# A change to a kernel

A Trainium2 kernel in raw Bass. Each change is traced through the code before it is run; then its result is given, and at the end why.

## The inputs

From the reference program:

~~~python
D_MODEL = 2048
BATCH = 1
SEQ = 256
DEPTH = 1
GRID_W = 64
CTX_LEN = 256
EPS = 1e-6
M_HEADS = 8
M_HEAD_DIM = 128
M_WIDTH = M_HEADS * M_HEAD_DIM
M_CHUNK = 128
CONV_K = 5
F_BIAS_LO = 3.0
F_BIAS_HI = 6.0
A_HEADS = 8
A_HALF_DIM = 64
A_V_DIM = 2 * A_HALF_DIM
A_WIDTH = A_HEADS * A_V_DIM
Q_BLOCK = 128
ROPE_BASE = 10000.0
P_HEADS = 8
N_KEYS = 128
N_EXPERTS = N_KEYS * N_KEYS
P_KEY_DIM = 256
P_TOPK = 16
TOKEN_BLOCK = 128
IN_SIZES = (M_WIDTH, M_WIDTH, M_WIDTH, M_WIDTH, 4 * M_HEADS, A_WIDTH, A_WIDTH, A_WIDTH, D_MODEL, D_MODEL)
P_IN = sum(IN_SIZES)
GATE_OFFSET = 4 * M_WIDTH
DEPTH_2 = 2
GLA_HEADS = 4
GLA_DK = D_MODEL // 16
GLA_DV = D_MODEL // 8
GLA_LOWRANK = 16
GLA_TAU = 16.0
GLA_CHUNK = 64
FOX_HEADS = 8
FOX_DH = D_MODEL // 16
FOX_W = FOX_HEADS * FOX_DH
FOX_BLOCK = 128
S5_WIDTH = D_MODEL
S5_GROUP_CH = 16
S5_GROUPS = S5_WIDTH // S5_GROUP_CH
S5_STATE = 64
N_EVEN = (DEPTH_2 + 1) // 2
N_ODD = DEPTH_2 // 2
AB_IN = sum(AB_SIZES)
def setup_inputs(seed=0):
    out = dict(first_inputs(seed))
    for name, value in second_inputs(seed + 1).items():
        if name != "x":
            out[name + "_2"] = value
    return out
def setup_inputs(seed=0):
    import zlib
    import numpy as np
    out = dict(_drawn_inputs(seed))
    spreads = {}
    factors = {'norm1_w': 8.0,
     'conv_b': 8.0,
     'm_norm_w': 8.0,
     'lambdas': 5.681,
     'a_norm_w': 8.0,
     'norm2_w': 8.0,
     'w_pq': 2.993,
     'expert_u': 3.36,
     'expert_v': 2.983,
     'ab_norm_g_2': 6.401,
     'gla_alpha_b_2': 37.712,
     'gla_head_g_2': 47.542,
     'fox_f_b_2': 5.645,
     'c_norm_g_2': 47.564,
     's5_lambda_re_2': 64.0,
     's5_lambda_im_2': 41.736,
     's5_log_step_2': 44.0,
     's5_b_re_2': 58.272,
     's5_b_im_2': 58.856,
     's5_c_re_2': 58.496,
     's5_c_im_2': 58.936,
     'glu_b_2': 64.0,
     'final_norm_g_2': 31.779}
    for name, (base, spread) in spreads.items():
        noise = np.random.default_rng([zlib.crc32(name.encode()), seed]).standard_normal(out[name].shape)
        drawn = base * np.exp(spread * noise) if base else spread * noise
        out[name] = jnp.asarray(drawn.astype(out[name].dtype))
    for name, factor in factors.items():
        out[name] = (out[name] * factor).astype(out[name].dtype)
    return out
~~~

## The kernel

This version passes the check below. Parts that the changes do not touch are left out, as marked.

~~~python
import math
from contextlib import ExitStack, contextmanager
import numpy as np
import concourse.bass as bass
from concourse import mybir
F32 = mybir.dt.float32
U32 = mybir.dt.uint32
F32R = mybir.dt.float32r
ALU = mybir.AluOpType
ACT = mybir.ActivationFunctionType
AX = mybir.AxisListType
P = 128
D = 2048
KT = D // P
# ... lines 15 to 18 left out
RING = 4
UNIT = 2048
LAM_INIT = 0.8 - 0.6 * math.exp(-0.3 * 0)
class Stages:
    def __init__(self, nc):
        self.nc = nc
        self.before = None
# ... lines 26 to 28 left out
        def sem(name):
            mine.append(stack.enter_context(self.nc.semaphore(name)))
            return mine[-1]
# ... lines 32 to 40 left out
        self.before = (stack, mine)
class Chain:
    def __init__(self, eng, sem):
        self.eng, self.sem, self.n, self.turn = eng, sem, 0, 0
# ... lines 45 to 48 left out
def loop(eng, n, body):
    if n == 1:
        body(0)
        return
    with eng.Fori(0, n) as i:
        body(i)
# ... lines 55 to 58 left out
def stream_buffers(sb, name, stack, slots=SLOTS):
    return [sb(f"{name}_ring", [P, slots, HALF], stack), sb(f"{name}_top", [P, PARTS, HALF], stack), sb(f"{name}_rest", [P, PARTS, HALF], stack)]
# ... lines 61 to 63 left out
    def __init__(self, nc, sem, name, source, high, low):
        self.nc, self.source, self.high, self.low = nc, source, high, low
        self.high_done, self.low_done = sem(f"{name}_high_done"), sem(f"{name}_low_done")
# ... lines 67 to 81 left out
    def sp_step(self, sp, h):
        pass
# ... lines 84 to 87 left out
    def act_step(self, act, u):
        pass
# ... lines 90 to 96 left out
    def __init__(self, nc, name, source, high, low):
        self.given = (nc, name, source, high, low)
# ... lines 99 to 101 left out
        for seg in segments:
# ... lines 103 to 111 left out
def stream(st, nc, name, w, segments, buffers, banks, hooks=None, small=()):
    units = 0
    for seg in segments:
        seg["at"] = units
        units += seg["n"] * (1 if seg["kind"] == "fm" else 4)
    ring, top, rest = buffers
    slots = ring.shape[1]
# ... lines 119 to 121 left out
    with st.stage() as (block, sem):
        unit_in = [sem(f"{name}_unit_in{s}") for s in range(slots)]
        topped, split_done, units_used = sem(f"{name}_topped"), sem(f"{name}_split_done"), sem(f"{name}_units_used")
        small_in, chain = sem(f"{name}_small_in"), sem(f"{name}_chain")
        for n, seg in enumerate(segments):
            seg["free"] = sem(f"{name}_free{n}")
        hooks.units_used = units_used
        hooks.bind(sem, segments)
        def tiles_of(seg):
            return seg["tiles"] if seg["kind"] == "tm" else 1
# ... lines 132 to 141 left out
        def _(pe):
# ... lines 143 to 146 left out
            for seg in segments:
                u0, ready, free = seg["at"], seg.get("ready"), seg["free"]
# ... lines 149 to 154 left out
                if seg["kind"] == "fm":
                    def body(i, seg=seg, u0=u0, ready=ready, bank_free=bank_free):
                        for s in range(RING):
                            bank_free(pe, i, s)
                            parts = 2 if seg.get("halves") else 1
                            for k in range(KT):
                                part = (2 * s + k // 8) % PARTS
                                if k % 8 == 0:
                                    pe.wait_ge(split_done, i * (2 * RING) + (2 * u0 + 2 * s + k // 8 + 1))
                                if k % 4 == 0 and ready:
                                    ready(pe, k // 4)
                                half, j = divmod(k, KT // parts)
                                n = seg["cols"] // parts
                                for m, (a, b) in enumerate(TERMS):
                                    weights = (top, rest)[a][:, part, (k % 8) * P:(k % 8 + 1) * P]
                                    mm = nc.tensor.matmul(banks[s][:, half * n:(half + 1) * n], fast(weights), fast(seg["rhs"](b, k)),
                                                          start=(j == 0 and m == 0), stop=(j == KT // parts - 1 and m == 2))
                                if k % 8 == 7:
                                    mm.then_inc(units_used, 1)
                    loop(pe, seg["n"] // RING, body)
                    seg["fills"] = seg["n"]
                else:
                    tiles = seg["tiles"]
                    per_body = RING // tiles
                    def body(i, seg=seg, u0=u0, ready=ready, bank_free=bank_free, tiles=tiles, per_body=per_body):
                        for c in range(per_body):
                            for g in range(8):
                                pe.wait_ge(split_done, i * (8 * per_body) + (2 * u0 + 8 * c + g + 1))
                                if g % 2 == 0 and ready:
                                    ready(pe, g // 2)
                                for t in range(tiles):
# ... lines 186 to 207 stand in the diff
        def emptied_at(engine):
            at = {}
            for seg in segments:
                if seg.get("on", "scalar") == engine:
                    for n in range(seg["n"]):
                        at[seg["at"] + (n if seg["kind"] == "fm" else 4 * n + 3)] = (seg, n)
            return at
        def empty(eng, u, seg, n, link):
            eng.wait_ge(units_used, 2 * u + 2)
            if seg["kind"] == "fm":
                seg["evac"](eng, n, banks[n % RING][:, 0:seg["cols"]], link).then_inc(seg["free"], 1)
            else:
                for t in range(seg["tiles"]):
                    bank = banks[(n * seg["tiles"] + t) % RING]
                    seg["evac"](eng, n, t, bank[:, :]).then_inc(seg["free"], 1)
        @block.scalar
        def _(act):
            done = [0]
# ... lines 226 to 234 left out
                act.sem_inc(seg["free"], RING)
# ... lines 236 to 248 left out
        def _(dve):
            done = [0]
# ... lines 251 to 258 left out
                dve.sem_inc(seg["free"], RING)
# ... lines 260 to 264 left out
            for u in range(units):
                for _ in range(2):
                    if done[0] < halves:
# ... lines 268 to 271 left out
        if hooks.uses_gp:
            block.gpsimd(hooks.gp)
# ... lines 274 to 285 stand in the diff
        gain = sb("mod_gain", [P, KT, 2])
        c2 = sb("mod_c", [P, KT, 2])
# ... lines 288 to 290 left out
        bg = sb("gate_b", [32, 1])
        gain_done = sem("mod_gain_done")
# ... lines 293 to 299 stand in the diff
        @block.sync
        def _(sp):
            sp.dma_start(c2[:, :, :], t["c2"]).then_inc(small_in, 16)
            sp.dma_start(w1[:, :], t["norm1_w"]).then_inc(small_in, 16)
            sp.dma_start(bm[:, :], t["b_mod"][:, 0:32]).then_inc(small_in, 16)
            sp.dma_start(wg[:, :, :], t["w_gate"]).then_inc(small_in, 16)
            sp.dma_start(bg[:, :], t["b_gate"]).then_inc(small_in, 16)
            sp.dma_start(hT[:, :, CTX:], t["x"]).then_inc(x_in, 16)
            sp.dma_start(hT[:, :, 0:CTX], t["ctx"]).then_inc(x_in, 16)
# ... lines 309 to 328 stand in the diff
                    nc.scalar.activation(hT[:, k, cols], hT[:, k, cols], ACT.Identity, scale=gain[:, k, s:s + 1], bias=modc[:, k, s:s + 1]).then_inc(h_done, 1)
            act.wait_ge(gates_done, 1)
# ... lines 331 to 358 stand in the diff
                    mm = nc.tensor.matmul(banks[6][0:32, :], fast(wg_parts[a][:, k, :]), fast(parts[b][:, k, :]),
                                          start=(k == 0 and m == 0), stop=(k == KT - 1 and m == 2))
            mm.then_inc(gates_done, 1)
# ... lines 362 to 398 stand in the diff
                dve.wait_ge(h_done, 2 * k + 2)
                nc.vector.tensor_copy(fast(parts[0][:, k, :]), hT[:, k, :]).then_inc(split_done, 1)
# ... lines 401 to 409 stand in the diff
    def bind(self, sem):
        self.summed, self.zeroed, self.row_done = sem(f"mod_summed{self.base}"), sem(f"mod_zeroed{self.base}"), sem(f"mod_row_done{self.base}")
        self.multiplied, self.picked = sem(f"mod_multiplied{self.base}"), sem(f"mod_picked{self.base}")
    def loads(self, gp):
        self.nc.gpsimd.memset(self.acc, 0.0).then_inc(self.zeroed, 1)
        for n in range(self.count):
# ... lines 416 to 420 left out
    def add_row(self, dve):
# ... lines 422 to 429 left out
        self.nc.vector.scalar_tensor_tensor(out=self.acc[:, g, :], in0=self.rows[:, n % 2, :], scalar=self.c_silu[:, k, 0:1],
                                            in1=self.acc[:, g, :], op0=ALU.mult, op1=ALU.add).then_inc(self.summed, 1)
    def sum_partitions(self, pe, banks):
        pe.wait_ge(self.summed, self.count)
        for n in range(self.count // 4):
            if n >= 4:
                pe.wait_ge(self.multiplied, n - 3)
            self.nc.tensor.matmul(banks[4 + n % 4][:, :], self.con["ones"], self.acc[:, n // 4, (n % 4) * 512:(n % 4 + 1) * 512], start=True, stop=True).then_inc(self.row_done, 1)
    def pick(self, dve, banks, n):
        out = self.product[:, n % 2, :].rearrange("p (f c) -> p f c", c=P)
        dve.wait_ge(self.row_done, n + 1)
# ... lines 441 to 476 stand in the diff
    with ExitStack() as own:
# ... lines 478 to 506 stand in the diff
            return own.enter_context(nc.sbuf_tensor(name, shape, F32))
        g32 = b["gate_rows"]
# ... lines 509 to 525 left out
        picked, abs_in = sem("gates_picked"), sem("gate_abs_in")
        logs, a_done, cols_done, cols_out = sem("gate_logs"), sem("gate_a_done"), sem("gate_cols_done"), sem("gate_cols_out")
        chain, achain, gchain = sem("gate_chain"), sem("gate_act_chain"), sem("rope_chain")
# ... lines 529 to 539 left out
                mm = nc.tensor.matmul(banks[1 + j][0:8, :], con["ident"][0:32, 8 * j:8 * j + 8], g32[:, :], start=True, stop=True)
# ... lines 541 to 551 left out
                    nc.tensor.matmul(banks[0][:, (4 * d + j) * 8:(4 * d + j) * 8 + 8], a[:, d, j * P:(j + 1) * P], con["ident"][0:8, 0:8], start=True, stop=True)
# ... lines 553 to 555 left out
                    mm = nc.tensor.matmul(banks[0][:, 64 + (2 * d + j) * 8:64 + (2 * d + j) * 8 + 8], em[:, d, j * P:(j + 1) * P], con["ident"][0:8, 0:8], start=True, stop=True)
# ... lines 557 to 610 left out
            nc.vector.tensor_tensor(g["rows"][:, :, :], cum[:, :, CTX:], top[:, :, CTX:], ALU.subtract).then_inc(a_done, 1)
# ... lines 612 to 628 left out
def mlstm(st, nc, t, banks, b, g, hm, con):
    with ExitStack() as own, st.stage() as (block, sem):
        def sb(name, shape):
            return own.enter_context(nc.sbuf_tensor(name, shape, F32))
# ... lines 633 to 637 left out
        part = sb("ml_part", [P, 2, P])
        small_in, scores, bent = sem("ml_small_in"), sem("ml_scores"), sem("ml_masked_done")
        exps, weighted, values, out_done = sem("ml_exps"), sem("ml_weighted"), sem("ml_values"), sem("ml_out_done")
        chain = sem("ml_chain")
# ... lines 642 to 657 left out
                nc.tensor.matmul(G(h)[:, :], sel[:, h, :], g["rows"][:, :, :].rearrange("p d t -> p (d t)"), start=True, stop=True).then_inc(scores, 1)
# ... lines 659 to 705 left out
                link(nc.vector.tensor_tensor(den[:, :], den[:, :], g["cols"][:, 64 + h:96:8], ALU.max))
# ... lines 707 to 724 left out
def differential_attention(st, nc, t, banks, b, oa, con):
    with ExitStack() as own, st.stage() as (block, sem):
        def sb(name, shape):
            return own.enter_context(nc.sbuf_tensor(name, shape, F32))
# ... lines 729 to 734 left out
        sums = sb("da_sums", [P, 2, 2])
        pT = sb("da_probs_t", [P, 2, 512])
        small_in, scores, maxed, exps = sem("da_small_in"), sem("da_scores"), sem("da_maxed"), sem("da_exps")
        mixed, turned, turned_out, values, out_done = sem("da_mixed"), sem("da_turned"), sem("da_turned_out"), sem("da_values"), sem("da_out_done")
        lam_sum, lam_exp, chain = sem("da_lam_sum"), sem("da_lam_exp"), sem("da_chain")
# ... lines 740 to 759 left out
                    mm = nc.tensor.transpose(banks[4 + n % 2][:, j * P:(j + 1) * P], probs[:, n % 2, 0, j * P:(j + 1) * P], con["ident"])
# ... lines 761 to 832 left out
def turn_to_columns(pe, nc, banks, first_bank, parts, con, ready, turned, emptied):
    for n in range(len(parts) // 4):
# ... lines 835 to 838 left out
            mm = nc.tensor.transpose(banks[first_bank + n % 2][:, j * P:(j + 1) * P], parts[4 * n + j], con["ident"])
        mm.then_inc(turned, 1)
def mixer_heads_out(st, nc, t, banks, hm, z, oa, yT, con):
    with ExitStack() as own, st.stage() as (block, sem):
        def sb(name, shape):
            return own.enter_context(nc.sbuf_tensor(name, shape, F32))
        wm = sb("mo_wm", [P, H * P])
        wa = sb("mo_wa", [P, P])
# ... lines 847 to 853 stand in the diff
        def _(sp):
            sp.dma_start(wm[:, :], t["m_norm_w"]).then_inc(small_in, 16)
            sp.dma_start(wa[:, :], t["a_norm_w"]).then_inc(small_in, 16)
        @block.scalar
# ... lines 858 to 863 stand in the diff
                act.wait_ge(turned, n + 1)
                nc.scalar.activation(yT[:, 2 * n:2 * n + 2, :], banks[n % 2][:, :].rearrange("p (f t) -> p f t", f=2), ACT.Copy).then_inc(emptied, 1)
        @block.vector
        def _(dve):
            link = Chain(dve, chain)
            for s in range(2):
                dve.wait_ge(squared, s + 1)
# ... lines 871 to 875 left out
            dve.wait_ge(small_in, 32)
            flat = hm[:, :, :, :].rearrange("p i h d -> p (i h) d")
# ... lines 878 to 883 stand in the diff
            link = Chain(gp, gchain)
            gp.wait_ge(small_in, 32)
# ... lines 886 to 888 left out
            link(nc.gpsimd.tensor_tensor(flat, flat, ms[:, 1, :].unsqueeze(2).broadcast_to([P, IT * H, P]), ALU.mult))
            nc.gpsimd.tensor_tensor(flat, flat, wa[:, :].unsqueeze(1).broadcast_to([P, IT * H, P]), ALU.mult).then_inc(d_done, 1)
        @block.tensor
        def _(pe):
            parts = [src[s][:, i, f, :] for s in range(2) for f in range(H) for i in range(IT)]
# ... lines 894 to 899 left out
def norm_columns(st, nc, name, banks, src, dst, gain_src, con, gain_of=None, shift=None):
    with ExitStack() as own, st.stage() as (block, sem):
        def sb(nm, shape):
            return own.enter_context(nc.sbuf_tensor(f"{name}_{nm}", shape, F32))
        squares = sb("squares", [P, KT, T])
        rstd = sb("rstd", [P, T])
        gain = sb("gain", [P, KT])
        w_in, squared, summed, mean_done = sem(f"{name}_gain_in"), sem(f"{name}_squared"), sem(f"{name}_summed"), sem(f"{name}_mean_done")
        root_done, chain, scaled, done = sem(f"{name}_root_done"), sem(f"{name}_chain"), sem(f"{name}_scaled"), sem(f"{name}_done")
# ... lines 909 to 927 left out
                mm = nc.tensor.matmul(banks[0][:, 0:T], con["ones"], squares[:, k, :], start=(k == 0), stop=(k == KT - 1))
# ... lines 929 to 944 left out
TOPK = 16
# ... lines 946 to 950 left out
        turned, emptied = sem("ps_turned"), sem("ps_emptied")
# ... lines 952 to 978 left out
def peer_experts(st, nc, t, banks, h2tm, scores, idxs, gates, con, xT, g2):
    SLOTS = 8
# ... lines 981 to 983 left out
    def sb(name, shape, dt=F32):
        return own.enter_context(nc.sbuf_tensor(name, shape, dt))
# ... lines 986 to 1002 left out
    pick = sb("se_pick", [P, 2, TOPK])
# ... lines 1004 to 1008 left out
        iota_in, chain, selected, exp_in, exp_out = sem("se_iota_in"), sem("se_chain"), sem("se_selected"), sem("se_exp_in"), sem("se_exp_out")
# ... lines 1010 to 1120 left out
                    nc.scalar.activation(diag[:, e % 4, :], con["ident"], ACT.Copy, scale=wts[:, tile, e:e + 1]).then_inc(diag_done, 1)
# ... lines 1122 to 1154 left out
        out_done, turned, emptied = sem("po_out"), sem("po_turned"), sem("po_emptied")
# ... lines 1156 to 1179 left out
        def sb(name, shape):
            return own.enter_context(nc.sbuf_tensor(name, shape, F32))
# ... lines 1182 to 1190 left out
        ones = sb("gl_ones", [P, T])
        small_in, low_done, low_out, ups, chain, achain = sem("gl_small_in"), sem("gl_low_done"), sem("gl_low_out"), sem("gl_ups"), sem("gl_chain"), sem("gl_achain")
# ... lines 1193 to 1242 left out
        def sb(name, shape):
            return own.enter_context(nc.sbuf_tensor(name, shape, F32))
# ... lines 1245 to 1250 left out
        at = sb("ga_at", [P, 2, G, T])
# ... lines 1252 to 1254 left out
        chain, gchain, at_done, values, inner = sem("ga_chain"), sem("ga_gchain"), sem("ga_at_done"), sem("ga_values"), sem("ga_inner")
# ... lines 1256 to 1372 left out
        def sb(name, shape):
            return own.enter_context(nc.sbuf_tensor(name, shape, F32))
# ... lines 1375 to 1380 left out
        sums = sb("fx_sums", [P, 2])
        pT = sb("fx_pt", [P, 2, T])
        small_in, scores, maxed, exps, normed = sem("fx_small_in"), sem("fx_scores_done"), sem("fx_maxed"), sem("fx_exps"), sem("fx_normed")
        turned, turned_out, values, out_done, rows_done, chain = sem("fx_turned"), sem("fx_turned_out"), sem("fx_values"), sem("fx_out_done"), sem("fx_rows_done"), sem("fx_chain")
# ... lines 1385 to 1409 left out
                    mm = nc.tensor.transpose(banks[2 + n % 2][:, j * P:(j + 1) * P], s[:, n % 2, j * P:(j + 1) * P], con["ident"])
# ... lines 1411 to 1475 left out
        def sb(name, shape):
            return own.enter_context(nc.sbuf_tensor(name, shape, F32))
# ... lines 1478 to 1480 left out
        small_in, squared, mean_done, root_done = sem("ao_small_in"), sem("ao_squared"), sem("ao_mean_done"), sem("ao_root_done")
        g_done, f_done, chain, turned, emptied = sem("ao_g_done"), sem("ao_f_done"), sem("ao_chain"), sem("ao_turned"), sem("ao_emptied")
        o3 = og[:, :, :, :].rearrange("p i g d -> p (i g) d")
        rows = og[:, :, :, :].rearrange("p i g d -> p i (g d)")
# ... lines 1485 to 1526 left out
        def sb(name, shape, stack=own):
            return stack.enter_context(nc.sbuf_tensor(name, shape, F32))
# ... lines 1529 to 1537 left out
                dict(kind="tm", n=4, tiles=2, lhs=lambda s, k, i: parts[s][:, k, i * P:(i + 1) * P],
                     evac=lambda act, c, tile, psum: nc.scalar.activation(v[:, tile, bass.ds(c * 512, 512)], psum, ACT.Copy)),
                dict(kind="tm", n=4, tiles=2, lhs=lambda s, k, i: parts[s][:, k, i * P:(i + 1) * P],
                     evac=lambda act, c, tile, psum: nc.scalar.activation(gates[:, tile, bass.ds(c * 512, 512)], psum, ACT.Silu)),
# ... lines 1542 to 1564 left out
        def sb(name, shape):
            return own.enter_context(nc.sbuf_tensor("sp_" + name, shape, F32))
# ... lines 1567 to 1572 left out
        small_in, chain, step_done, arg_done, mag_done, trig_done = sem("sp_small_in"), sem("sp_chain"), sem("sp_step"), sem("sp_arg"), sem("sp_mag"), sem("sp_trig")
# ... lines 1574 to 1654 left out
        def sb(name, shape):
            return own.enter_context(nc.sbuf_tensor("ss_" + name, shape, F32))
# ... lines 1657 to 1672 left out
        d_in, cleared, zeroed, chain, gchain = sem("ss_d_in"), sem("ss_cleared"), sem("ss_zeroed"), sem("ss_chain"), sem("ss_gchain")
        gt_done, turned, g_out = sem("ss_gt_done"), sem("ss_turned"), sem("ss_g_out")
        h_done, within, m_out = sem("ss_h_done"), sem("ss_within"), sem("ss_m_out")
        stacked, driven, x_in = sem("ss_stacked"), sem("ss_driven"), sem("ss_x_in")
        scanned, y_done, z_out, d_done = sem("ss_scanned"), sem("ss_y_done"), sem("ss_z_out"), sem("ss_d_done")
# ... lines 1678 to 1720 left out
                        mm = nc.tensor.transpose(banks[n % 2][:, j * P:(j + 1) * P], gt[:, 2 * n + j // 2, j % 2, :, :].rearrange("p s c -> p (s c)"), con["ident"])
# ... lines 1722 to 1873 left out
    def __init__(self, nc, ug, parts, sig, out):
        super().__init__(nc, "glu", ug, *parts)
        self.nc, self.ug, self.sig, self.out = nc, ug, sig, out
# ... lines 1877 to 1895 left out
        def sb(name, shape, stack=own):
            return stack.enter_context(nc.sbuf_tensor(name, shape, F32))
# ... lines 1898 to 1981 left out
class BranchChain(Hooks):
    uses_gp = True
    def __init__(self, nc, t, yT, y, sums, banks, gates, total, m, xT):
        self.nc, self.t, self.yT, self.y_parts, self.sums, self.banks, self.xT = nc, t, yT, y, sums, banks, xT
        self.gates, self.total, self.m = gates, total, m
# ... lines 1987 to 1995 left out
    def sp_step(self, sp, h):
        if h == 2 * (2 * KT + 8):
            sp.wait_ge(self.sums.row_done, self.sums.count // 4)
            sp.dma_start(self.xT[:, :, :], self.t["x"]).then_inc(self.x_in, 16)
    def act_step(self, act, u):
        if u in (4, 8, 12, 16):
            self.y.cast(act, u // 4 - 1)
# ... lines 2003 to 2029 left out
def first_mixer(st, nc, t, banks, con, xT, modc2, c_silu):
    with ExitStack() as own:
        def sb(name, shape, stack=own):
            return stack.enter_context(nc.sbuf_tensor(name, shape, F32))
        gate_rows = sb("gate_rows", [32, 512])
# ... lines 2035 to 2037 left out
        with ExitStack() as s1:
# ... lines 2039 to 2046 stand in the diff
        yT = k_cols[:, 0:8, :].rearrange("p a (b t) -> p (a b) t", b=2)
        with ExitStack() as s1:
# ... lines 2049 to 2056 stand in the diff
        hm = sb("h_m", [P, IT, H, P], att)
        oa = sb("o_a", [P, IT, H, P], att)
# ... lines 2059 to 2062 left out
        with ExitStack() as s2:
            buffers = stream_buffers(sb, "b", s2)
            hx = m = [part[:, :, CTX:] for part in h]
# ... lines 2066 to 2075 stand in the diff
            def mix_out(dve, f, psum, link):
                return nc.vector.scalar_tensor_tensor(out=xT[:, f, :], in0=psum, scalar=modc2[:, f:f + 1], in1=xT[:, f, :], op0=ALU.mult, op1=ALU.add)
            stream(st, nc, "mix", t["w_mix"], [
                dict(kind="fm", n=32, cols=T, rhs=lambda s, k: hx[s][:, k, :], evac=gate_out),
# ... lines 2080 to 2086 stand in the diff
            return stack.enter_context(nc.sbuf_tensor(name, shape, dt))
        idxs = sb("peer_idx", [P, IT, P], dt=U32)
# ... lines 2089 to 2091 left out
        with ExitStack() as s1:
# ... lines 2093 to 2095 left out
            with ExitStack() as s2:
                parts = (sb("h2_top", [P, KT, T], s2), sb("h2_rest", [P, KT, T], s2))
# ... lines 2098 to 2101 left out
def program(nc, t, out):
    with ExitStack() as ctx:
# ... lines 2104 to 2108 left out
        modc2 = ctx.enter_context(nc.sbuf_tensor("modc2", [P, 64], F32))
        xT = ctx.enter_context(nc.sbuf_tensor("xT", [P, KT, T], F32))
        c_silu = ctx.enter_context(nc.sbuf_tensor("c_silu", [P, KT, 2], F32))
# ... lines 2112 to 2133 left out
def layout(i):
# ... lines 2135 to 2138 left out
    at = np.cumsum([0] + sizes)
    w, bi = i["w_in"][0], i["b_in"][0]
    part = lambda a, n: a[..., at[n]:at[n + 1]]
    o["c2"] = np.stack([columns(i["c"][0]), columns(i["c_ctx"])], -1)
    o["norm1_w"] = columns(i["norm1_w"][0])
    o["b_mod"] = columns(i["b_mod"][0])
    o["w_mod"] = i["w_mod"][0]
    o["x"] = fm(i["x"][0])
    o["ctx"] = fm(i["ctx"][0])
# ... lines 2148 to 2154 stand in the diff
    o["conv_b"] = columns(i["conv_b"][0])
    o["lambdas"] = np.broadcast_to(i["lambdas"][0][None], (P, 4, 64))
    o["m_norm_w"] = np.broadcast_to(i["m_norm_w"][0].reshape(1, MW), (P, MW))
    o["a_norm_w"] = np.broadcast_to(i["a_norm_w"][0].reshape(1, P), (P, P))
    o["b_in_gates"] = np.concatenate([columns(part(bi, n)) for n in (ga, gb)], 1)
    o["w_mix"] = np.concatenate([tiles_fm(part(w, n)) for n in (ga, gb)]
# ... lines 2161 to 2205 left out
~~~

## The check

Each version is built for the chip and then run in the instruction-level simulator with its race detector on. The run must end, and the outputs must be finite and agree with the reference within bounds. A version can fail by a data race, a semaphore race, a deadlock, NaN or inf, wrong values, a read of memory that it has not written, or a refusal by the build. The simulator fills memory that was never written with NaN and refuses most reads of bytes that still belong to an earlier tile.

## Change 1, to the kernel above

~~~diff
--- before.py
+++ after.py
@@ -186,22 +186,15 @@
                                     bank = banks[c * tiles + t]
                                     if g == 0:
                                         bank_free(pe, i, c * tiles + t)
-                                        if seg.get("bias") is not None:
-                                            chunk = i * per_body + c
-                                            nc.tensor.matmul(bank[:, :], seg["pick"](chunk), seg["bias"], start=True, stop=False)
                                     for k in range(2):
                                         for m, (a, b) in enumerate(TERMS):
                                             weights = (top, rest)[b][:, g % PARTS, k * 512:(k + 1) * 512]
                                             mm = nc.tensor.matmul(
                                                 bank[:, :], fast(seg["lhs"](a, 2 * g + k, t)), fast(weights),
-                                                start=(g == 0 and k == 0 and m == 0 and seg.get("bias") is None),
+                                                start=(g == 0 and k == 0 and m == 0),
                                                 stop=(g == 7 and k == 1 and m == 2))
                                 mm.then_inc(units_used, 1)
-                    if seg.get("bias") is not None:
-                        for i in range(seg["n"] // per_body):
-                            body(i)
-                    else:
-                        loop(pe, seg["n"] // per_body, body)
+                    loop(pe, seg["n"] // per_body, body)
                     seg["fills"] = seg["n"] * tiles
                 before = seg
             hooks.pe_end(pe)
@@ -274,12 +267,13 @@
 H = 8
 MW = 1024
 CTX = 256
-def first_gates_and_modulation(st, nc, t, hT, parts, ring, acc, banks, modc, c_silu, gate_rows, con):
+def first_gates_and_modulation(st, nc, t, hT, parts, ring, banks, modc, c_silu, gate_rows, con):
     with ExitStack() as own, st.stage() as (block, sem):
         def sb(name, shape):
             return own.enter_context(nc.sbuf_tensor(name, shape, F32))
         squares = sb("mod_squares", [P, KT, 512])
-        rows = sb("mod_rows", [2, UNIT])
+        rows = sb("mod_rows", [P, 2, 512])
+        c_wide = sb("mod_c_wide", [P, KT, 32])
         rstd = sb("mod_rstd", [P, 512])
         w1 = sb("mod_w1", [P, KT])
         bm = sb("mod_b", [P, 32])
@@ -293,7 +287,7 @@
         h_done, gates_done, gates_out = sem("mod_h_done"), sem("gates_done"), sem("gates_out")
         small_in, x_in = sem("mod_small_in"), sem("mod_x_in")
         unit_in = [sem(f"mod_unit_in{s}") for s in range(RING)]
-        units_used, acc_used, acc_columns = sem("mod_units_used"), sem("mod_acc_used"), sem("mod_acc_columns")
+        units_used, wide_zeroed = sem("mod_units_used"), sem("mod_wide_zeroed")
         squared, summed = sem("mod_squared"), sem("mod_summed")
         silu_done, rows_done, turned = sem("mod_silu_done"), sem("mod_rows_done"), sem("mod_turned")
         mean_done, root_done, chain = sem("mod_mean_done"), sem("mod_root_done"), sem("mod_chain")
@@ -309,20 +303,22 @@
             for u in range(2 * KT):
                 k, g = divmod(u, 2)
                 if u >= RING:
-                    sp.wait_ge(*((units_used, k - 1) if g else (acc_used, 2 * (k - 1))))
+                    sp.wait_ge(units_used, u - RING + 1)
                 sp.dma_start(ring[:, u % RING, :], t["w_mod"][k * P:(k + 1) * P, g * UNIT:(g + 1) * UNIT]).then_inc(unit_in[u % RING], 16)
         @block.scalar
         def _(act):
             act.wait_ge(small_in, 80)
             nc.scalar.activation(c_silu[:, :, :], c2[:, :, :], ACT.Silu).then_inc(silu_done, 1)
+            act.wait_ge(wide_zeroed, 1)
+            nc.scalar.activation(c_wide[:, :, 0:2], c2[:, :, :], ACT.Silu).then_inc(silu_done, 1)
             act.wait_ge(x_in, 32)
             for q in range(4):
                 nc.scalar.activation(squares[:, 4 * q:4 * q + 4, :], hT[:, 4 * q:4 * q + 4, :], ACT.Square).then_inc(squared, 1)
             act.wait_ge(mean_done, 1)
             nc.scalar.activation(rstd[:, :], rstd[:, :], ACT.Sqrt).then_inc(root_done, 1)
-            act.wait_ge(units_used, KT)
-            for b in range(4):
-                nc.scalar.activation(rows[:, b * 512:(b + 1) * 512], banks[b][0:2, :], ACT.Copy).then_inc(rows_done, 1)
+            act.wait_ge(units_used, 2 * KT)
+            for g in range(2):
+                nc.scalar.activation(rows[:, g, :], banks[g][:, :], ACT.Copy).then_inc(rows_done, 1)
             act.wait_ge(gain_done, 1)
             for k in range(KT):
                 for s, cols in enumerate((slice(CTX, 512), slice(0, CTX))):
@@ -331,28 +327,25 @@
             nc.scalar.activation(gate_rows[:, :], banks[6][0:32, :], ACT.Identity, bias=bg[:, 0:1]).then_inc(gates_out, 1)
         @block.tensor
         def _(pe):
-            pe.wait_ge(silu_done, 1)
-            for k in range(KT):
-                u = 2 * k + 1
+            pe.wait_ge(silu_done, 2)
+            for u in range(2 * KT):
+                k, g = divmod(u, 2)
                 pe.wait_ge(unit_in[u % RING], 16 * (u // RING + 1))
                 for b in range(4):
-                    mm = nc.tensor.matmul(banks[b][0:2, :], c_silu[:, k, :], ring[:, u % RING, b * 512:(b + 1) * 512],
+                    mm = nc.tensor.matmul(banks[g][32 * b:32 * b + 32, :], c_wide[:, k, :], ring[:, u % RING, b * 512:(b + 1) * 512],
                                           start=(k == 0), stop=(k == KT - 1))
                 mm.then_inc(units_used, 1)
-                if 3 <= k < 7:
-                    pe.wait_ge(squared, k - 2)
-                    for j in range(4 * (k - 3), 4 * (k - 3) + 4):
+                if 8 <= u < 12:
+                    pe.wait_ge(squared, u - 7)
+                    for j in range(4 * (u - 8), 4 * (u - 8) + 4):
                         mm = nc.tensor.matmul(banks[4][:, :], con["ones"], squares[:, j, :], start=(j == 0), stop=(j == KT - 1))
-                    if k == 6:
+                    if u == 11:
                         mm.then_inc(summed, 1)
-            pe.wait_ge(acc_used, 2 * KT)
-            for f in range(KT):
-                for s in range(2):
-                    nc.tensor.matmul(banks[5][:, 2 * f + s:2 * f + s + 1], acc[:, s, f * P:(f + 1) * P], con["ones"][:, 0:1], start=True, stop=True)
-            pe.wait_ge(rows_done, 4)
-            for f in range(KT):
-                mm = nc.tensor.matmul(banks[5][:, 2 * (KT + f):2 * (KT + f) + 2], rows[:, f * P:(f + 1) * P], con["ident"][0:2, 0:2], start=True, stop=True)
-            mm.then_inc(turned, 1)
+            for g in range(2):
+                pe.wait_ge(rows_done, g + 1)
+                for i in range(4):
+                    mm = nc.tensor.transpose(banks[2 + g][:, i * P:(i + 1) * P], rows[:, g, i * P:(i + 1) * P], con["ident"])
+                mm.then_inc(turned, 1)
             for k in range(KT):
                 pe.wait_ge(split_done, 2 * k + 4)
                 for m, (a, b) in enumerate(((0, 0), (0, 1), (1, 0))):
@@ -362,37 +355,22 @@
         @block.vector
         def _(dve):
             link = Chain(dve, chain)
-            def add_rows(k):
-                u = 2 * k
-                dve.wait_ge(unit_in[u % RING], 16 * (u // RING + 1))
-                for s in range(2):
-                    if k == 0:
-                        nc.vector.tensor_scalar(acc[:, s, :], ring[:, u % RING, :], c_silu[:, k, s:s + 1], None, ALU.mult).then_inc(acc_used, 1)
-                    else:
-                        dve.wait_ge(acc_used, 2 * k - 1 + s)
-                        nc.vector.scalar_tensor_tensor(out=acc[:, s, :], in0=ring[:, u % RING, :], scalar=c_silu[:, k, s:s + 1], in1=acc[:, s, :],
-                                                       op0=ALU.mult, op1=ALU.add).then_inc(acc_used, 1)
-            dve.wait_ge(silu_done, 1)
-            for k in range(8):
-                add_rows(k)
+            nc.vector.memset(c_wide[:, :, :], 0.0).then_inc(wide_zeroed, 1)
             dve.wait_ge(small_in, 80)
             nc.vector.tensor_copy(fast(wg_parts[0][:, :, :]), wg[:, :, :]).then_inc(split_done, 1)
             dve.wait_ge(split_done, 1)
             nc.vector.tensor_tensor(fast(wg_parts[1][:, :, :]), wg[:, :, :], wg_parts[0][:, :, :], ALU.subtract).then_inc(split_done, 1)
-            add_rows(8)
             dve.wait_ge(summed, 1)
             nc.vector.tensor_scalar(rstd[:, :], banks[4][:, :], 1.0 / D, EPS, ALU.mult, ALU.add).then_inc(mean_done, 1)
-            add_rows(9)
             dve.wait_ge(root_done, 1)
             link(nc.vector.reciprocal(rstd[:, :], rstd[:, :]))
-            for k in range(10, KT):
-                add_rows(k)
-                if k < 14:
-                    q = k - 10
-                    link(nc.vector.tensor_tensor(hT[:, 4 * q:4 * q + 4, :], hT[:, 4 * q:4 * q + 4, :], rstd[:, :].unsqueeze(1).broadcast_to([P, 4, 512]), ALU.mult))
-            dve.wait_ge(turned, 1)
-            link(nc.vector.tensor_tensor(modc[:, 0:32, :], banks[5][:, 0:64].rearrange("p (f s) -> p f s", s=2),
-                                         bm[:, :].unsqueeze(2).broadcast_to([P, 32, 2]), ALU.add))
+            for q in range(4):
+                link(nc.vector.tensor_tensor(hT[:, 4 * q:4 * q + 4, :], hT[:, 4 * q:4 * q + 4, :], rstd[:, :].unsqueeze(1).broadcast_to([P, 4, 512]), ALU.mult))
+            for g in range(2):
+                dve.wait_ge(turned, g + 1)
+                link(nc.vector.tensor_tensor(modc[:, 16 * g:16 * g + 16, :].rearrange("p (j i) r -> p j i r", i=4),
+                                             banks[2 + g][:, :].rearrange("p (i j r) -> p j i r", i=4, r=32)[:, :, :, 0:2],
+                                             bm[:, 16 * g:16 * g + 16].rearrange("p (j i) -> p j i", i=4).unsqueeze(3).broadcast_to([P, 4, 4, 2]), ALU.add))
             nc.vector.scalar_tensor_tensor(out=gain[:, :, :], in0=modc[:, 16:32, :], scalar=1.0,
                                            in1=w1[:, :].unsqueeze(2).broadcast_to([P, KT, 2]), op0=ALU.add, op1=ALU.mult).then_inc(gain_done, 1)
             for k in range(KT):
@@ -401,9 +379,9 @@
                 dve.wait_ge(split_done, 2 * k + 3)
                 nc.vector.tensor_tensor(fast(parts[1][:, k, :]), hT[:, k, :], parts[0][:, k, :], ALU.subtract).then_inc(split_done, 1)
 class ModulationSums:
-    def __init__(self, nc, t, con, groups, base, rows, acc, c_silu, modc2, first, bias, product):
+    def __init__(self, nc, t, con, groups, base, rows, acc, c_silu, modc2, first, found, product):
         self.nc, self.t, self.con, self.rows_in, self.groups, self.base = nc, t, con, con["mod_rows_in"], groups, base
-        self.rows, self.acc, self.c_silu, self.bias, self.product = rows, acc, c_silu, bias, product
+        self.rows, self.acc, self.c_silu, self.found, self.product = rows, acc, c_silu, found, product
         self.count = KT * len(groups)
         self.cols = modc2[:, first * KT:(first + len(groups)) * KT]
         self.n = 0
@@ -441,36 +419,44 @@
         self.nc.vector.tensor_tensor(out, banks[4 + n % 4][:, :].rearrange("p (f c) -> p f c", c=P),
                                      self.con["ident"].unsqueeze(1).broadcast_to([P, 4, P]), ALU.mult).then_inc(self.multiplied, 1)
         dve.wait_ge(self.multiplied, n + 1)
-        self.nc.vector.reduce_sum(self.cols[:, 4 * n:4 * n + 4], out, axis=AX.X).then_inc(self.picked, 1)
+        self.nc.vector.reduce_sum(self.found[:, 4 * n:4 * n + 4], out, axis=AX.X).then_inc(self.picked, 1)
     def add_bias(self, dve):
         dve.wait_ge(self.picked, self.count // 4)
-        self.nc.vector.tensor_tensor(self.cols, self.cols, self.bias[:, :], ALU.add).then_inc(self.picked, 1)
+        self.nc.vector.tensor_tensor(self.cols, self.cols, self.found, ALU.add).then_inc(self.picked, 1)
     def done(self, eng):
         eng.wait_ge(self.picked, self.count // 4 + 1)
 class FirstChain(Hooks):
     uses_gp = True
-    def __init__(self, nc, sums, ones_of_v, banks):
-        self.nc, self.sums, self.ones_of_v, self.banks = nc, sums, ones_of_v, banks
+    def __init__(self, nc, t, sums, ones_of_v, brow, banks):
+        self.nc, self.t, self.sums, self.ones_of_v, self.brow, self.banks = nc, t, sums, ones_of_v, brow, banks
     def bind(self, sem, segments):
         self.sums.bind(sem)
-        self.ones_set = sem("v_ones_set")
+        self.ones_set, self.bias_in = sem("v_ones_set"), [sem("in_bias_in0"), sem("in_bias_in1")]
+        self.v_free, self.z_free = segments[2]["free"], segments[3]["free"]
+    def sp_step(self, sp, h):
+        c, at = divmod(h + 2 - 2 * 2 * KT, 8)
+        if at == 0 and 0 <= c < 6:
+            if 2 <= c < 6:
+                sp.wait_ge(self.v_free, RING + 4 * (c - 1))
+            sp.dma_start(self.brow[:, c % 2, :], self.t["b_in_rows"][c]).then_inc(self.bias_in[c % 2], 16)
     def gp(self, gp):
         self.sums.loads(gp)
         gp.wait_ge(self.sums.row_done, self.sums.count // 4)
         self.nc.gpsimd.memset(self.ones_of_v, 1.0).then_inc(self.ones_set, 1)
         gp.wait_ge(self.ones_set, 1)
-    def act_step(self, act, u):
-        if u == 2 * KT:
-            act.wait_ge(self.sums.row_done, self.sums.count // 4)
     def dve_step(self, dve, u):
+        if u >= 2 * KT and (u + 2) % 4 == 0:
+            c = (u - 2 * KT) // 4
+            dve.wait_ge(self.bias_in[c % 2], 16 * (c // 2 + 1))
         if u < 2 * KT:
             self.sums.add_row(dve)
         if u == 2 * KT - 1:
             for n in range(4):
                 self.sums.pick(dve, self.banks, n)
-        elif 2 * KT <= u < 2 * KT + 4:
-            self.sums.pick(dve, self.banks, u - 2 * KT + 4)
-        elif u == 2 * KT + 4:
+        elif 2 * KT <= u < 2 * KT + 2:
+            self.sums.pick(dve, self.banks, 2 * (u - 2 * KT) + 4)
+            self.sums.pick(dve, self.banks, 2 * (u - 2 * KT) + 5)
+        elif u == 2 * KT + 2:
             self.sums.add_bias(dve)
             self.sums.done(dve)
 def first_projection(st, nc, t, hp, buffers, banks, c_silu, acc, rows, modc2, b, con):
@@ -478,29 +464,28 @@
         def sb(name, shape):
             return own.enter_context(nc.sbuf_tensor(name, shape, F32))
         bias = sb("in_bias", [P, 32])
-        brow = sb("in_brow", [6, 512])
-        mbias = sb("in_mod_bias", [P, 2 * KT])
-        product = b["gate_g"]
+        brow = sb("in_brow", [P, 2, 512])
+        found = rows[:, 1, 0:2 * KT]
+        product = rows[:, 0, 0:1024].rearrange("p (s n) -> p s n", s=2)
         def columns(dst, base):
             def evac(act, f, psum, link):
                 return nc.scalar.activation(one(dst, f + base[0]), psum, ACT.Identity, bias=bias[:, f + base[1]:f + base[1] + 1])
             return evac
-        def v_out(act, c, tile, psum):
-            return nc.scalar.activation(b["v"][:, tile, c * 4:c * 4 + 4, 0:P], psum.rearrange("p (h d) -> p h d", d=P), ACT.Copy)
-        def z_out(act, c, tile, psum):
-            return nc.scalar.activation(b["z"][:, tile, c * 512:c * 512 + 512], psum, ACT.Sigmoid)
-        def row(first):
-            return lambda c: con["ident"][0:6, c + first:c + first + 1].broadcast_to([6, P])
-        sums = ModulationSums(nc, t, con, (2, 3), 0, rows, acc, c_silu, modc2, 0, mbias, product)
+        def v_out(dve, c, tile, psum):
+            return nc.vector.tensor_tensor(b["v"][:, tile, c * 4:c * 4 + 4, 0:P], psum.rearrange("p (h d) -> p h d", d=P),
+                                           brow[:, c % 2, :].rearrange("p (h d) -> p h d", d=P), ALU.add)
+        def z_out(dve, c, tile, psum):
+            return nc.vector.tensor_tensor(b["z"][:, tile, c * 512:c * 512 + 512], psum, brow[:, c % 2, :], ALU.add)
+        sums = ModulationSums(nc, t, con, (2, 3), 0, rows, acc, c_silu, modc2, 0, found, product)
         tokens = lambda s, k: hp[:, s, k, CTX:]
         rows_of = lambda first: lambda s, k, i: hp[:, s, k, first + i * P:first + (i + 1) * P]
         stream(st, nc, "in", t["w_in"], [
             dict(kind="fm", n=16, cols=T, rhs=tokens, evac=columns(b["q"], (0, 0))),
             dict(kind="fm", n=16, cols=512, rhs=lambda s, k: hp[:, s, k, :], evac=columns(b["k"], (0, 16))),
-            dict(kind="tm", n=4, tiles=4, lhs=rows_of(0), evac=v_out, pick=row(0), bias=brow[:, :], lead=lambda pe: sums.sum_partitions(pe, banks)),
-            dict(kind="tm", n=2, tiles=2, lhs=rows_of(CTX), evac=z_out, pick=row(4), bias=brow[:, :]),
-        ], buffers, banks, FirstChain(nc, sums, b["v"][:, :, :, P:P + 1], banks),
-            small=[(bias[:, :], t["b_in"]), (brow[:, :], t["b_in_rows"]), (mbias[:, :], t["b_mod"][:, 2 * KT:4 * KT])])
+            dict(kind="tm", n=4, tiles=4, on="vector", lhs=rows_of(0), evac=v_out, lead=lambda pe: sums.sum_partitions(pe, banks)),
+            dict(kind="tm", n=2, tiles=2, on="vector", lhs=rows_of(CTX), evac=z_out),
+        ], buffers, banks, FirstChain(nc, t, sums, b["v"][:, :, :, P:P + 1], brow, banks),
+            small=[(bias[:, :], t["b_in"]), (modc2[:, 0:2 * KT], t["b_mod"][:, 2 * KT:4 * KT])])
 def gates_conv_rope(st, nc, t, banks, b, g, con):
     with ExitStack() as own, st.stage() as (block, sem):
         def sb(name, shape):
@@ -847,7 +832,7 @@
         sq = sb("mo_sq", [P, 2, IT * H, P])
         ms = sb("mo_ms", [P, 2, IT * H])
         small_in, squared, mean_done, root_done = sem("mo_small_in"), sem("mo_squared"), sem("mo_mean_done"), sem("mo_root_done")
-        d_done, m_done, chain, gchain = sem("mo_d_done"), sem("mo_m_done"), sem("mo_chain"), sem("mo_gchain")
+        sig_done, d_done, m_done, chain, gchain = sem("mo_sig_done"), sem("mo_d_done"), sem("mo_m_done"), sem("mo_chain"), sem("mo_gchain")
         turned, emptied, inv_done = sem("mo_turned"), sem("mo_emptied"), sem("mo_inv_done")
         src = (hm, oa)
         @block.sync
@@ -858,6 +843,7 @@
         def _(act):
             for s in range(2):
                 nc.scalar.activation(sq[:, s, :, :], src[s][:, :, :, :].rearrange("p i h d -> p (i h) d"), ACT.Square).then_inc(squared, 1)
+            nc.scalar.activation(z[:, :, :], z[:, :, :], ACT.Sigmoid).then_inc(sig_done, 1)
             act.wait_ge(mean_done, 1)
             nc.scalar.activation(ms[:, :, :], ms[:, :, :], ACT.Sqrt).then_inc(root_done, 1)
             for n in range(8):
@@ -878,6 +864,7 @@
             link(nc.vector.tensor_tensor(flat, flat, ms[:, 0, :].unsqueeze(2).broadcast_to([P, IT * H, P]), ALU.mult))
             rows = hm[:, :, :, :].rearrange("p i h d -> p i (h d)")
             link(nc.vector.tensor_tensor(rows, rows, wm[:, :].unsqueeze(1).broadcast_to([P, IT, H * P]), ALU.mult))
+            dve.wait_ge(sig_done, 1)
             nc.vector.tensor_tensor(rows, rows, z[:, :, :], ALU.mult).then_inc(m_done, 1)
         @block.gpsimd
         def _(gp):
@@ -2039,8 +2026,7 @@
             hT = sb("hT", [P, KT, 512], s1)
             modc = sb("modc", [P, 32, 2], s1)
             ring = sb("mod_ring", [P, 4, UNIT], s1)
-            acc = xT[:, :, :].rearrange("p (g k) t -> p g (k t)", g=2)
-            first_gates_and_modulation(st, nc, t, hT, h, ring, acc, banks, modc, c_silu, gate_rows, con)
+            first_gates_and_modulation(st, nc, t, hT, h, ring, banks, modc, c_silu, gate_rows, con)
         k_cols = sb("k_cols", [P, 16, 512])
         z = sb("z_rows", [P, IT, 1024], att)
         b = {"q": xT, "k": k_cols, "v": sb("v_rows", [P, 4, 16, P + 1], att), "gate_rows": gate_rows, "z": z}
@@ -2049,8 +2035,7 @@
             v_flat = b["v"][:, :, :, :].rearrange("p i h d -> p (i h d)")
             acc = v_flat[:, 0:2 * UNIT].rearrange("p (g n) -> p g n", g=2)
             rows = v_flat[:, 2 * UNIT:4 * UNIT].rearrange("p (s n) -> p s n", s=2)
-            buffers = stream_buffers(sb, "in", s1, slots=3)
-            b["gate_g"] = sb("in_product", [P, 2, 512], s1)
+            buffers = stream_buffers(sb, "in", s1)
             first_projection(st, nc, t, hp, buffers, banks, c_silu, acc, rows, modc2, b, con)
         g = {"rows": sb("gate_g", [8, 2, T], att), "cols": sb("gate_cols", [P, 96], att)}
         gates_conv_rope(st, nc, t, banks, b, g, con)
@@ -2066,10 +2051,10 @@
             y = [part[:, :, 0:CTX] for part in h]
             gsig = sb("merge_gates", [P, 2, KT, T], s2)
             gflat = gsig[:, :, :, :].rearrange("p a f t -> p (a f) t")
-            gb, mbias = sb("merge_bias", [P, 32], s2), sb("merge_mod_bias", [P, 2 * KT], s2)
+            gb, found = sb("merge_bias", [P, 32], s2), sb("merge_mod_found", [P, 2 * KT], s2)[:, :]
             acc = xT[:, :, :].rearrange("p (g k) t -> p g (k t)", g=2)
             rows = k_cols[:, 8:16, :].rearrange("p (s k) n -> p s (k n)", s=2)
-            sums = ModulationSums(nc, t, con, (4, 5), 16 * KT, rows, acc, c_silu, modc2, 2, mbias, sb("merge_product", [P, 2, 512], s2))
+            sums = ModulationSums(nc, t, con, (4, 5), 16 * KT, rows, acc, c_silu, modc2, 2, found, sb("merge_product", [P, 2, 512], s2))
             chain = BranchChain(nc, t, yT, y, sums, banks, gsig, sb("merge_sum", [P, T], s2), m, xT)
             def gate_out(act, f, psum, link):
                 return nc.scalar.activation(gflat[:, f, :], psum, ACT.Sigmoid, bias=gb[:, f:f + 1])
@@ -2080,7 +2065,7 @@
                 dict(kind="fm", n=16, cols=512, halves=True, on="vector", rhs=lambda s, k: y[s][:, k, :], evac=chain.merge,
                      lead=lambda pe: sums.sum_partitions(pe, banks)),
                 dict(kind="fm", n=16, cols=T, on="vector", rhs=lambda s, k: m[s][:, k, :], evac=mix_out)],
-                buffers, banks, chain, small=[(gb[:, :], t["b_in_gates"]), (mbias[:, :], t["b_mod"][:, 4 * KT:6 * KT])])
+                buffers, banks, chain, small=[(gb[:, :], t["b_in_gates"]), (modc2[:, 2 * KT:4 * KT], t["b_mod"][:, 4 * KT:6 * KT])])
 def peer_block(st, nc, t, banks, con, xT, modc2):
     with ExitStack() as own:
         def sb(name, shape, stack=own, dt=F32):
@@ -2148,7 +2133,7 @@
     qm, km, vm, zm, gm, qa, ka, va, ga, gb = range(10)
     o["w_in"] = np.concatenate([tiles_fm(part(w, n)) for n in (qm, qa, km, ka)] + [tiles_tm(part(w, n)) for n in (vm, va, zm)])
     o["b_in"] = np.concatenate([columns(part(bi, n)) for n in (qm, qa, km, ka)], 1)
-    o["b_in_rows"] = np.concatenate([part(bi, n) for n in (vm, va, zm)]).reshape(6, 512)
+    o["b_in_rows"] = np.concatenate([part(bi, n) for n in (vm, va, zm)]).reshape(6, 1, 512).repeat(P, 1)
     o["w_gate"] = part(w, gm).reshape(KT, P, 32).transpose(1, 0, 2)
     o["b_gate"] = part(bi, gm).reshape(32, 1)
     o["conv_w"] = i["conv_w"][0].reshape(5, 16, P).transpose(2, 1, 0)
~~~

### Trace

1. Hunks in order.
- `stream`: the bias matmul leaves the "tm" body. `start` loses its bias term, and every "tm" segment goes through `loop`.
- `first_gates_and_modulation` signature and buffers: `acc` goes, `rows` becomes `[P, 2, 512]`, `c_wide` `[P, KT, 32]` is new.
- Semaphores: `acc_used` and `acc_columns` go, `wide_zeroed` comes.
- SP and ACT: ring wait `u - RING + 1`, a second Silu into `c_wide`, two bank copies.
- PE: 32 units into `banks[0]` and `banks[1]` by quadrant, transposes into `banks[2]` and `banks[3]`.
- DVE: `add_rows` goes, `modc` is built from banks 2 and 3.
- `ModulationSums`: `bias` becomes `found`, and `self.cols` holds the bias beforehand.
- `FirstChain`: `sp_step` loads `brow`, `act_step` goes, and `dve_step` has new indices.
- `first_projection`: `brow` `[P, 2, 512]`; `found` and `product` move into `rows`; v and z are emptied on DVE.
- `mixer_heads_out`: in-place Sigmoid of `z`, with `sig_done`.
- `first_mixer`: no `acc` for the first stage, default `slots`, no `in_product`, merge `found`, `modc2` loaded by `small`.
- `layout`: `b_in_rows` becomes `[6, P, 512]`.

2. Modulation matmuls. DVE's first instruction is the memset of `c_wide`, incrementing `wide_zeroed`. ACT waits for 1 and writes columns 0:2, and PE waits `silu_done` 2. Unit 0 is k=0, g=0: four matmuls with 32 stationary columns write partitions 0, 32, 64 and 96 onward of `banks[0]`, `start` true. Do four starts in one bank erase each other? The Trainium skill's PSUM page says `first_mm` clears bits per bank and per quadrant written, so the four groups are independent. Unit 31 (k=15, g=1) closes `banks[1]`.

3. Ring and squares. At u=4 SP waits `units_used` 1, so slot 0 has been consumed; at u=31 it waits 28. PE waits `16 * (u // RING + 1)`: 16 at u=0, 128 at u=31. Squares run at u=8..11 waiting 1..4, and `summed` increments after j=15. `units_used` is attached to `mm` before `mm` is rebound to a squares matmul, so the count remains one per unit and ACT's wait for 32 is met.

4. Is the column mapping right? Row 32j+r of `rows[:, g, :]` holds output columns g·2048 + j·512 onward. Transpose i puts element (32j+r, 128i+p) at partition p, column 128i+32j+r of `banks[2+g]`. The view `(i j r) -> p j i r` with r=32 reads that, and lands it at 16g+4j+i, which is column block g·2048+512j+128i. `bm` uses the same index. PE writes bank 3 while DVE reads bank 2, which are different banks. `gain` follows the links. Clean.

5. Removed waits here. DVE no longer waits `silu_done`, and no longer reads `c_silu` in this stage. It writes `hT` after `root_done`, which follows `summed`, hence all four Squares and `x_in`. Closed. SBUF for this stage shrinks: `rows` costs 4 KiB instead of 8, and `c_wide` adds 2.

6. `brow` traffic. `sp_step` at h=62 gives c=0, h=70 c=1, h=78 c=2. At c=2 it waits `v_free` ≥ 4+4=8: the initial RING plus chunk 0's four tiles. At c=5 it waits 20, meaning chunk 3, the previous user of slot 1. DVE waits at u=34 for c=0 (16), at u=38 for c=1 (16), and at u=54 for c=5 (48). Chunk 0 is emptied at u=35. SP's stop at h=78 needs units up to 35, already loaded, so no cycle shows. How `dve_step` sits relative to `empty` is in left-out lines, but the gap of one unit covers either order.

7. `ModulationSums` bookkeeping. count is 32, so eight picks: u=31 does 0..3, u=32 does 4 and 5, u=33 does 6 and 7, and u=34 calls `add_bias`, which waits `picked` 8. `self.cols` is `modc2[:, 0:32]`, filled by the `small` DMA; the wait for `small_in` is left out. The second use, 32:64, is disjoint from what `mix_out` reads.

8. Now the new homes. `rows` is `v_flat[:, 2 * UNIT:4 * UNIT]`, elements 4096..8191 of a 8256-element partition row. `product = rows[:, 0, 0:1024]` is 4096..5119 and `found = rows[:, 1, 0:2 * KT]` is 6144..6175. Do they collide with the incoming rows? Rows 30 and 31 occupied slots 0 and 1; a pick waits `row_done`, and PE's sums wait `summed` for all 32, so those reads are over. Does `v_out` overwrite them too soon? Chunk 0 is emptied at u=35, after `add_bias` and `done` at u=34, and DVE has by then also passed `row_done` 8, so `acc` is free as well. Both close.

9. The third writer of `v` is GpSimd: `self.nc.gpsimd.memset(self.ones_of_v, 1.0)`, over `b["v"][:, :, :, P:P + 1]`. Its flat elements are 129m+128 for m=0..63. Does any fall in `product`? m=32 gives 4256, then 4385, 4514, 4643, 4772, 4901 and 5030: seven elements, three in slot 0 (4096..4607) and four in slot 1 (4608..5119). For `found`, m=46 gives 6062 and m=47 gives 6191, so that range is missed.

10. When does the memset run? Its guard is `gp.wait_ge(self.sums.row_done, self.sums.count // 4)`, so `row_done` 8, i.e. all eight sum matmuls done. In `sum_partitions`, matmul n=7 waits only `multiplied` 4, so picks 0..3 have multiplied by then. Pick 7 has `dve.wait_ge(self.row_done, n + 1)`, the same value 8. So DVE writes product slot 1 for pick 7, and its `reduce_sum` reads it, released by the very event that releases GpSimd. GpSimd waits for neither `multiplied` beyond that nor `picked`, and DVE never waits `ones_set`. Picks 4..6 may also still be running.

11. Could another wait order the pair? The printed `gp` body has only the `row_done` wait before the memset, and `pick` and `add_bias` use only `row_done`, `multiplied` and `picked`. In the old code `product` was `b["gate_g"]`, a separate `in_product` buffer, so this overlap is new. Beyond the race, a late multiply would replace some ones with products, and a late memset would put 1.0 into a sum for `modc2`.

12. Remaining places. `z` is emptied without the Sigmoid; ACT applies it in place with `sig_done`, and DVE waits that before multiplying. The merge `found` is its own buffer, and its `product` stays separate. The default slot count enlarges the ring by an amount the left-out constants hide, against 4 KiB freed.

13. Weighing: the unordered overlap between GpSimd's ones and DVE's pick 7 exists on every schedule, because both start from `row_done` 8 and share elements such as 4643. Wrong values could follow but depend on timing, and a space refusal is only a remote possibility. The forecast is a data race in the `in` stream, reported between the memset of `ones_of_v` and the writes or reads of `product`.

Verdict before the run: it fails with a data race (chance of passing: 4 in 100).

### Result

The version failed with a data race.

~~~text
RaceCondition: Single-core race (core 0)
WRITE(v_rows) without proper synchronization with prior op READ(v_rows) which is DVE instruction #152, but this WRITE is only synchronized with DVE instructions through #151.
Prior Instruction I-2422 : DVE TensorReduce wait:S[mod_multiplied0]>=4 out=[dt.float32@v_rows_set+6156:[[8256, 128], [1, 4]]] in=[dt.float32@v_rows_set+4608:[[8256, 128], [128, 4], [1, 128]]] op=AluOpType.add axis=AxisListType.X  update:S[mod_picked0]++1
Current Instruction I-2628 :  PL Memset wait:S[mod_row_done0]>=8 out=[dt.float32@v_rows_set+128:[[8256, 128], [129, 64]]] mode=Const constant=1065353216  update:S[v_ones_set]++1
~~~

## Trying a fix

Steps 9 and 10 found it: `in` at 4608 is `product` slot 1 and `out` at 6156 is `found` column 12, so pick 3's reduce meets the memset. `multiplied` 4 covers #151 only. The memset must wait for `picked`; `sums.done(gp)` supplies 9.

~~~diff
--- before.py
+++ after.py
@@ -443,4 +443,5 @@
         self.sums.loads(gp)
         gp.wait_ge(self.sums.row_done, self.sums.count // 4)
+        self.sums.done(gp)
         self.nc.gpsimd.memset(self.ones_of_v, 1.0).then_inc(self.ones_set, 1)
         gp.wait_ge(self.ones_set, 1)
~~~

Eight reduces and the bias add raise `picked` to exactly 9, so every access to `product` precedes the memset. DVE's picks wait on PE and on DVE, never on `ones_set`, so no cycle arises. `v_out` writes only columns 0 to P-1, apart from the ones. What remains is a fault hidden by the race: the order of `brow` loads, or `small_in` counts in left-out lines. A pass is likely. Chance of passing: 85 in 100.

The patched version passed the check.

The passing run confirms that `picked` 9 orders the memset after every use of `product`; the patched version was not run on a chip. The fault is cured. "`multiplied` 4 covers #151 only" is too narrow: the order holds through #151, earlier instructions included. Given up is the memset's overlap with the picks and, since 8 would suffice, with the bias add. A separate `product` buffer would also remove this overlap, if there is room for it. The forecast's remaining risks rested on left-out lines.

## Why change 1 failed

A wait orders only what precedes the increments it awaits: a point in the producer's work says nothing of what its consumers still read, beyond what the producer itself had waited for. Here `row_done` 8 carries only `multiplied` 4, and pick 3's reduce comes after that increment. The rule comes from the code and the message. The Trainium skill's architecture page calls unsynchronised concurrent access to one memory a real hazard.

Before the change `product` was a buffer of its own, and the same wait covered all that the memset then shared, `acc` and `rows` as read for the sums. A chip could give wrong values, depending on timing (not run).

The trace in hindsight. The forecast was right. Steps 9 and 10 decided it.

Step 9 is false in "seven elements, three in slot 0": m=31 gives 4127, so there are eight, four in each slot.

Step 10 followed pick 7. That overlap is real, but the checker named pick 3's reduction; the step notes that picks 0..3 have multiplied, and stops short of saying that pick 3's reduce is already unordered.

The placing of `dve_step` against `empty` (step 6), the `small_in` wait (step 7) and the ring's enlargement (step 12) rested on left-out lines. The patched version passes with all three unchanged, which settles them for the check, the space doubt included.

To carry over. When scratch moves into a buffer that another engine also fills, list the strided elements that engine writes and check that its wait follows the scratch's last read, not merely an event that an earlier consumer needed.
